# A change to a kernel

A Trainium2 kernel in Tile. Each change is traced through the code before it is run; then its result is given, and at the end why.

## The inputs

From the reference program:

~~~python
D_MODEL = 1024
BATCH = 1
SEQ = 512
DEPTH = 1
GRID_W = 64
CTX_LEN = 256
NA_HEADS = 8
NA_HEAD_DIM = 64
NA_WIDTH = NA_HEADS * NA_HEAD_DIM
NA_KH = 8
NA_KW = 16
NA_QB_W = 16
NA_KB_W = NA_QB_W + NA_KW
NA_NCB = GRID_W // NA_QB_W
HG_HEADS = 4
HG_DK = 128
HG_WIDTH = HG_HEADS * HG_DK
HG_CHUNK = 64
MIX_WIDTH = NA_WIDTH + HG_WIDTH
IN_COLS = 3 * NA_WIDTH + 5 * HG_WIDTH
PEER_HEADS = 8
PEER_NKEYS = 128
PEER_EXPERTS = PEER_NKEYS * PEER_NKEYS
PEER_TOPK = 16
PEER_DQ = 256
PEER_BLOCK = 128
N_MOD = 6
EPS = 1e-6
kernel_name = "hybrid_natten_hgrn2_peer_dit_layer"
_drawn_inputs = setup_inputs
def setup_inputs(seed: int = 0) -> dict:
    key = jax.random.key(seed)
    ks = jax.random.split(key, 18)
    def nrm(k, shape, scale):
        return jax.random.normal(k, shape, jnp.float32) * scale
    return {
        'x': nrm(ks[0], (BATCH, SEQ, D_MODEL), 1.0),
        'c': nrm(ks[1], (BATCH, D_MODEL), 1.0),
        'ctx': nrm(ks[2], (BATCH, CTX_LEN, D_MODEL), 1.0),
        'c_ctx': nrm(ks[3], (D_MODEL,), 1.0),
        'w_mod': nrm(ks[4], (DEPTH, D_MODEL, N_MOD * D_MODEL), 0.5 * D_MODEL ** -0.5),
        'b_mod': nrm(ks[5], (DEPTH, N_MOD * D_MODEL), 0.01),
        'norm1': 1.0 + nrm(ks[6], (DEPTH, D_MODEL), 0.05),
        'norm2': 1.0 + nrm(ks[7], (DEPTH, D_MODEL), 0.05),
        'w_in': nrm(ks[8], (DEPTH, D_MODEL, IN_COLS), D_MODEL ** -0.5),
        'w_out': nrm(ks[9], (DEPTH, MIX_WIDTH, D_MODEL), MIX_WIDTH ** -0.5),
        'na_rpb': nrm(ks[10], (DEPTH, NA_HEADS, 2 * NA_KH - 1, 2 * NA_KW - 1), 0.2),
        'hg_lb': nrm(ks[11], (DEPTH + 1, 2, HG_WIDTH), 1.0),
        'hg_norm': 1.0 + nrm(ks[12], (DEPTH, HG_WIDTH), 0.05),
        'peer_wq': nrm(ks[13], (DEPTH, D_MODEL, PEER_HEADS * PEER_DQ), D_MODEL ** -0.5),
        'peer_keys': nrm(ks[14], (DEPTH, PEER_HEADS, 2, PEER_NKEYS, PEER_DQ // 2), (PEER_DQ // 2) ** -0.5),
        'peer_u': nrm(ks[15], (DEPTH, PEER_EXPERTS, D_MODEL), D_MODEL ** -0.5),
        'peer_v': nrm(ks[16], (DEPTH, PEER_EXPERTS, D_MODEL), PEER_HEADS ** -0.5),
        'norm_f': 1.0 + nrm(ks[17], (D_MODEL,), 0.05),
    }
def setup_inputs(seed=0):
    import zlib
    import numpy as np
    out = dict(_drawn_inputs(seed))
    spreads = {}
    factors = {'ctx': 2.84,
     'b_mod': 5.42,
     'norm1': 5.128,
     'norm2': 18.254,
     'na_rpb': 8.0,
     'hg_lb': 5.21,
     'hg_norm': 6.628}
    for name, (base, spread) in spreads.items():
        noise = np.random.default_rng([zlib.crc32(name.encode()), seed]).standard_normal(out[name].shape)
        drawn = base * np.exp(spread * noise) if base else spread * noise
        out[name] = jnp.asarray(drawn.astype(out[name].dtype))
    for name, factor in factors.items():
        out[name] = (out[name] * factor).astype(out[name].dtype)
    return out
~~~

## The kernel

This version passes the check below. Parts that the changes do not touch are left out, as marked.

~~~python
import itertools
from contextlib import ExitStack
import numpy as np
import concourse.bass as bass
import concourse.tile as tile
from concourse import mybir
from concourse._compat import with_exitstack
from concourse.masks import make_identity
F32 = mybir.dt.float32
F32R = mybir.dt.float32r
F16 = mybir.dt.float16
U32 = mybir.dt.uint32
I32 = mybir.dt.int32
AF = mybir.ActivationFunctionType
ALU = mybir.AluOpType
AX = mybir.AxisListType
PSUM = bass.MemoryType.PSUM
P = 128
D = 1024
KT = D // P
T = 512
TC = 256
NT = T // P
GW = 64
ROWS = T // GW
NAH, NAD = 8, 64
HGH = 4
NL = 7
PH, NK, TOPK = 8, 128, 16
EPS = 1e-6
NEG = -1.0e30
UP = 2.0 ** 62
VBLOCKS = ((0, 1), (2, 3), (4, 5), (6, 7), (1, 4), (3, 6))
WINDOW = ((0, 1), (1, 4), (2, 5), (2, 3))
WTYPE = (0, 1, 1, 2)
def act_tables(tc, name):
    tc.keep_in_program_order(tc.nc.scalar.preload_act_table_set(name))
LN_EXP = "natural_log_exp_and_others"
def split(nc, hi, lo, src, hi_eng=None, lo_eng=None):
    if hi_eng is nc.scalar or hi_eng is None:
        nc.scalar.activation(out=hi, in_=src, func=AF.Copy)
    else:
        hi_eng.tensor_copy(out=hi, in_=src)
    (lo_eng or nc.vector).tensor_tensor(out=lo, in0=src, in1=hi.bitcast(F32), op=ALU.subtract)
def mm3(nc, out, lhs, rhs, n, start=True, stop=True):
    for k in range(n):
        (lh, ll), (rh, rl) = lhs(k), rhs(k)
        nc.tensor.matmul(out=out, lhsT=lh, rhs=rh, start=start and k == 0, stop=False)
        nc.tensor.matmul(out=out, lhsT=lh, rhs=rl, start=False, stop=False)
        nc.tensor.matmul(out=out, lhsT=ll, rhs=rh, start=False, stop=stop and k == n - 1)
def rstd_newton(nc, room, ss, n, eng):
    v, y, t = room
    nc.vector.tensor_scalar(out=v, in0=ss, scalar1=1.0 / n, scalar2=EPS, op0=ALU.mult, op1=ALU.add)
    nc.scalar.activation(out=t, in_=v, func=AF.Ln)
    nc.scalar.activation(out=y, in_=t, func=AF.Exp, scale=-0.5)
    eng.tensor_tensor(out=t, in0=y, in1=y, op=ALU.mult)
    eng.tensor_tensor(out=t, in0=t, in1=v, op=ALU.mult)
    nc.vector.tensor_scalar(out=t, in0=t, scalar1=-0.5, scalar2=1.5, op0=ALU.mult, op1=ALU.add)
    eng.tensor_tensor(out=y, in0=y, in1=t, op=ALU.mult)
    return y
@with_exitstack
def layer(ctx: ExitStack, tc: tile.TileContext, a: dict):
    nc = tc.nc
    const = ctx.enter_context(tc.tile_pool(name="const", bufs=1))
    ident = const.tile([P, P], F32, name="ident")
    make_identity(nc, ident)
    ones = const.tile([P, P], F32, name="ones")
    nc.vector.memset(ones, 1.0)
    cols = const.tile([P, a["cols"].shape[1]], F32, name="cols")
    nc.sync.dma_start(out=cols, in_=a["cols"])
    bmod = cols[:, 0:48]
    n1c, n2c, hgc = cols[:, 48:56], cols[:, 56:64], cols[:, 64:68]
    ccols = cols[:, 68:84].rearrange("p (k c) -> p k c", c=2)
    modx = const.tile([P, 48], F32, name="modx")
    modc = const.tile([P, 16], F32, name="modc")
    s1x = const.tile([P, KT], F32, name="s1x")
    s1c = const.tile([P, KT], F32, name="s1c")
    s2x = const.tile([P, KT], F32, name="s2x")
    proj_pool = tc.tile_pool(name="proj", bufs=1)
    proj = proj_pool.__enter__()
    ff = [proj.tile([P, 4, 512], F32, name=f"ff{d}") for d in range(2)]
    ffc = [proj.tile([P, 2, 512], F32, name=f"ffc{d}") for d in range(2)]
    vi = proj.tile([P, 4, 512], F32, name="vi")
    vic = proj.tile([P, 2, 512], F32, name="vic")
    kna = proj.tile([P, 4, T], F32, name="kna")
    knac = proj.tile([P, 4, TC], F32, name="knac")
    vna = proj.tile([P, 6, 512], F32, name="vna")
    vnac = proj.tile([P, 2, 512], F32, name="vnac")
    qh = proj.tile([P, 4, T], F32, name="qh")
    sg = proj.tile([P, 4, T], F32, name="sg")
    qna = proj.tile([P, 4, T], F32, name="qna")
    dram = ctx.enter_context(tc.tile_pool(name="dram", bufs=1, space=bass.MemoryType.DRAM))
    v_dram = dram.tile([T, 512], F32, name="v_dram")
    input_projection(tc, a, const, ident, ones, cols, bmod, n1c, hgc, ccols, modx, modc, s1x, s1c,
                     ff, ffc, vi, vic, kna, knac, vna, vnac, qh, sg, qna, v_dram)
    right = ExitStack()
    early = right.enter_context(tc.tile_pool(name="early", bufs=2, side="right", reuse_waits="tile"))
    mixp = right.enter_context(tc.tile_pool(name="mixp", bufs=1, side="right", reuse_waits="tile"))
    mix = mixp.tile([P, KT, T], F32, name="mix")
    mixers(tc, a, early, ident, ones, ff, ffc, vi, vic, kna, knac, vna, vnac, qh, sg, qna, mix)
    proj_pool.__exit__(None, None, None)
    h2p = ctx.enter_context(tc.tile_pool(name="h2p", bufs=1, reuse_waits="tile"))
    h2 = [h2p.tile([P, KT, T], F32R, name=f"h2{i}") for i in range(2)]
    hg = h2p.tile([P, D], F32, name="hg")
    xnat = dram.tile([T, D], F32, name="xnat")
    nc.vector.tensor_tensor(out=modx[:, 16:48], in0=modx[:, 16:48], in1=bmod[:, 16:48], op=ALU.add)
    nc.vector.scalar_tensor_tensor(out=s2x, in0=modx[:, 32:40], scalar=1.0, in1=n2c, op0=ALU.add, op1=ALU.mult)
    output_projection(tc, a, ident, ones, modx, s2x, mix, h2, hg, xnat)
    right.close()
    experts(tc, ctx, a, dram, ident, modx, h2, hg, xnat)
def pairs(n):
    return [(x, y) for x in range(n) for y in range(n // (x + 1))]
NEAR, NC_ = len(pairs(8)), len(pairs(TOPK))
WBLK = 32
REP = 4
GSCALE = 2.0 ** 14
ND = NT - 1
GRP = 4
NG = NK // GRP
TD = ND * P
class Retrieval:
    def __init__(self, tc, ctx, a):
        nc = self.nc = tc.nc
        self.tc, self.a = tc, a
        self.pool = lambda c, name, bufs, **kw: c.enter_context(tc.tile_pool(name=name, bufs=bufs, reuse_waits="tile", **kw))
        one = self.pool(ctx, "r1", 1)
        self.top = one.tile([P, NT, PH, TOPK], F32, name="top")
        self.ex = one.tile([P, NT, PH, TOPK], F32, name="ex")
    def top16(self, vals, ids, src):
        nc = self.nc
        rest = self.wk.tile([P, NK], F32, name="rest", bufs=2)[:, 0:src.shape[-1]]
        nc.vector.max(vals[:, 0:8], src)
        nc.vector.max_index(ids[:, 0:8], vals[:, 0:8], src)
        nc.vector.match_replace(rest, vals[:, 0:8], src, -3.0e38)
        nc.vector.max(vals[:, 8:16], rest)
        nc.vector.max_index(ids[:, 8:16], vals[:, 8:16], rest)
    def run(self, h2, step):
        nc, a = self.nc, self.a
        with ExitStack() as ctx:
            w = Weights(self.tc, ctx, a["wq"], WQB, 256)
            wk = self.wk = self.pool(ctx, "rwk", 1)
            ps = self.pool(ctx, "rps", 2, space=PSUM)
            at = wk.tile([P, NC_ + NEAR], F32, name="at")
            nc.scalar.dma_start(out=at, in_=a["at"])
            self.at_all = wk.tile([P, NC_, 8], F16, name="at_all")
            self.at_near = wk.tile([P, NEAR, 8], F16, name="at_near")
            for dst, sl in ((self.at_all, slice(0, NC_)), (self.at_near, slice(NC_, NC_ + NEAR))):
                nc.gpsimd.tensor_copy(out=dst, in_=at[:, sl][:, :, None].to_broadcast(list(dst.shape)))
            ranking = iter(())
            cols = []
            def load(p):
                if p < PH:
                    w.load(p, pin=p > 0)
                    cols.append([w.col(c) for c in range(2)])
            load(0)
            for p in range(PH):
                keys = wk.tile([P, 2, NK], F32, name="keys", bufs=2)
                nc.sync.dma_start(out=keys, in_=a["keys"][:, 2 * p:2 * p + 2])
                s = wk.tile([P, 2, NT, NK], F32, name="score", bufs=2)
                for c in range(2):
                    qp = ps.tile([P, T], F32, name="qp")
                    mm3(nc, qp, cols[p][c], lambda k: tuple(t[:, k] for t in h2), KT)
                    q = wk.tile([P, T], F32, name="q", bufs=2)
                    nc.scalar.activation(out=q, in_=qp, func=AF.Copy)
                    sp = ps.tile([P, NT, NK], F32, name="sp")
                    for m in range(NT):
                        nc.tensor.matmul(out=sp[:, m], lhsT=q[:, m * P:(m + 1) * P], rhs=keys[:, c], start=True, stop=True)
                    if c:
                        load(p + 1)
                    nc.scalar.activation(out=s[:, c], in_=sp, func=AF.Copy)
                if p < PH - 1:
                    step()
                if p % 2 == 0:
                    val = wk.tile([P, NT, 2, 2, TOPK], F32, name="val", bufs=2)
                    idx = wk.tile([P, NT, 2, 2, TOPK], U32, name="idx", bufs=2)
                for m in range(NT):
                    for c in range(2):
                        self.top16(val[:, m, p % 2, c], idx[:, m, p % 2, c], s[:, c, m])
                        next(ranking, None)
                if p % 2:
                    for _ in ranking:
                        pass
                    rows = lambda t: t.rearrange("p m h c k -> p (m h) c k")
                    ranking = self.rank(p - 1, rows(val), rows(idx))
            for _ in ranking:
                pass
    def add_pairs(self, eng, dst, src, n):
        x = at = 0
        while x < n:
            ny = n // (x + 1)
            nx = sum(1 for u in range(x, n) if n // (u + 1) == ny)
            shape = [P, src.shape[1], nx, ny]
            eng.tensor_tensor(out=dst[:, :, at:at + nx * ny].rearrange("p r (x y) -> p r x y", y=ny),
                              in0=src[:, :, 0, x:x + nx][:, :, :, None].to_broadcast(shape),
                              in1=src[:, :, 1, 0:ny][:, :, None, :].to_broadcast(shape), op=ALU.add)
            x, at = x + nx, at + nx * ny
    def rank(self, p, val, idx):
        nc, wk, R = self.nc, self.wk, 2 * NT
        idf = wk.tile([P, R, 2, TOPK], F32, name="idf")
        nc.gpsimd.tensor_scalar(out=idf[:, :, 0], in0=idx[:, :, 0], scalar1=float(NK), scalar2=None, op0=ALU.mult)
        nc.gpsimd.tensor_copy(out=idf[:, :, 1], in_=idx[:, :, 1])
        cand = wk.tile([P, R, NC_], F32, name="cand")
        cide = wk.tile([P, R, NC_], F32, name="cide")
        near = wk.tile([P, R, NEAR], F32, name="near")
        self.add_pairs(nc.vector, cand, val, TOPK)
        yield
        self.add_pairs(nc.gpsimd, near, idf, 8)
        self.add_pairs(nc.gpsimd, cide, idf, TOPK)
        pos = wk.tile([P, R, TOPK], U32, name="pos")
        posf = wk.tile([P, R, TOPK], F16, name="posf")
        sums = [0] * R
        for r in range(R):
            self.top16(self.top[:, r // 2, p + r % 2], pos[:, r], cand[:, r])
            if r % 2:
                yield
        nc.vector.tensor_copy(out=posf, in_=pos)
        late = None
        for r in range(0, R, 2):
            hits = []
            for k0, n, at, e in ((0, NEAR, self.at_near, near), (8, NC_, self.at_all, cide)):
                shape = [P, 2, n, 8]
                hot = wk.tile(shape, F16, name=f"hot{k0}")
                hit = wk.tile(shape, F32, name=f"hit{k0}", bufs=2)
                sl = slice(k0, k0 + 8)
                nc.vector.tensor_tensor(out=hot, in0=at[:, None].to_broadcast(shape),
                                        in1=posf[:, r:r + 2, sl][:, :, None, :].to_broadcast(shape), op=ALU.is_equal)
                eng = nc.vector if p == PH - 2 and (r // 2, k0) in LASTV else nc.gpsimd
                eng.tensor_tensor(out=hit, in0=hot, in1=e[:, r:r + 2][:, :, :, None].to_broadcast(shape), op=ALU.mult)
                hits.append((self.ex[:, r // 2, p:p + 2, sl], hit))
            yield
            for out, hit in late or ():
                nc.vector.tensor_reduce(out=out, in_=hit.rearrange("p h n k -> p h k n"), axis=AX.X, op=ALU.add)
            late = hits
        yield
        for out, hit in late:
            nc.vector.tensor_reduce(out=out, in_=hit.rearrange("p h n k -> p h k n"), axis=AX.X, op=ALU.add)
    def softmax(self, wk):
        nc = self.nc
        top = self.top.rearrange("p m h k -> p (m h) k")
        sm = wk.tile([P, NT * PH], F32, name="sm")
        bc = lambda t: t.to_broadcast([P, NT * PH, TOPK])
        mx = wk.tile([P, NT * PH], F32, name="mx")
        nc.vector.tensor_copy(out=mx, in_=top[:, :, 0])
        nc.vector.tensor_tensor(out=top, in0=top, in1=bc(mx[:, :, None]), op=ALU.subtract)
        nc.scalar.activation(out=top, in_=top, func=AF.Exp)
        nc.vector.tensor_reduce(out=sm, in_=top, axis=AX.X, op=ALU.add)
        nc.vector.reciprocal(out=sm, in_=sm)
        nc.vector.tensor_tensor(out=top, in0=top, in1=bc(sm[:, :, None]), op=ALU.mult)
    def slots(self, m, wk, ps, ident, eT, gw):
        nc = self.nc
        flat = lambda t: t[:, m].rearrange("p h k -> p (h k)")
        sl = slice(m * P, (m + 1) * P)
        eu, ru = (wk.tile([P, P], U32, name=n) for n in ("eu", "ru"))
        rc = wk.tile([P, 2, P], F32, name="rc")
        nc.vector.tensor_copy(out=eu, in_=flat(self.ex))
        t = ps.tile([P, 3, P], F32, name="et", bufs=1)
        for i, (op, imm) in enumerate(((ALU.logical_shift_right, 7), (ALU.bitwise_and, NK - 1))):
            nc.vector.tensor_scalar(out=ru, in0=eu, scalar1=imm, scalar2=None, op0=op)
            nc.vector.tensor_copy(out=rc[:, i], in_=ru)
            nc.tensor.transpose(out=t[:, i], in_=rc[:, i], identity=ident)
        nc.tensor.transpose(out=t[:, 2], in_=flat(self.top), identity=ident)
        times = lambda x: x[:, :, None].to_broadcast([P, P, REP])
        for i in range(2):
            nc.scalar.activation(out=eT[:, i, sl], in_=times(t[:, i]), func=AF.Copy)
        nc.scalar.activation(out=gw[:, 0, sl], in_=times(t[:, 2]), func=AF.Copy, scale=GSCALE)
        nc.vector.scalar_tensor_tensor(out=gw[:, 1, sl], in0=times(t[:, 2]), scalar=GSCALE, in1=gw[:, 0, sl], op0=ALU.mult, op1=ALU.subtract)
class Routing:
    NB, DB = 4, 8
    def __init__(self, tc, ctx, a, ps, eT, g, W):
        nc = self.nc = tc.nc
        pool = lambda name, bufs, **kw: ctx.enter_context(tc.tile_pool(name=name, bufs=bufs, reuse_waits="tile", **kw))
        self.wk, self.st, self.ps = pool("wwk", 3), pool("wst", 2), ps
        self.eT, self.g, self.W = eT, g, W
        raw = self.st.tile([P, NK, WBLK], F32, name="stage").rearrange("p i t -> p (i t)")[:, 0:NK]
        nc.scalar.dma_start(out=raw, in_=a["iota"])
        self.iota = self.wk.tile([P, self.DB, NK], F16, name="iota16", bufs=1)
        nc.vector.tensor_copy(out=self.iota, in_=raw[:, None].to_broadcast([P, self.DB, NK]))
    def block(self, b):
        nc, NB, DB = self.nc, self.NB, self.DB
        stage = self.st.tile([P, NK, WBLK], F32, name="stage")
        runs = lambda x: x.rearrange("p t (n r) -> p t n r", r=REP)
        for g in range(0, WBLK, DB):
            at = b * WBLK + g
            hot, hg = (self.wk.tile([P, 2, DB, NK], F16, name=n) for n in ("hot", "hg"))
            some = lambda x, i: x[:, i, at:at + DB][:, :, None].to_broadcast([P, DB, NK // REP, REP])
            for i in range(2):
                nc.vector.tensor_tensor(out=runs(hot[:, i]), in0=runs(self.iota), in1=some(self.eT, i), op=ALU.is_equal)
            for i in range(2):
                nc.vector.tensor_tensor(out=runs(hg[:, i]), in0=runs(hot[:, 0]), in1=some(self.g, i), op=ALU.mult)
            for h in range(0, DB, NB):
                o = self.ps.tile([P, NB, NK], F32, name="wo")
                for t in range(NB):
                    for i in range(2):
                        nc.tensor.matmul(out=o[:, t], lhsT=hot[:, 1, h + t], rhs=hg[:, i, h + t], start=(i == 0), stop=(i == 1))
                nc.scalar.activation(out=stage[:, :, g + h:g + h + NB].rearrange("p i t -> p t i"), in_=o, func=AF.Copy,
                                     scale=1.0 / GSCALE)
        nc.sync.dma_start(out=self.W[:, :, b].rearrange("g j x -> j g x"), in_=stage.rearrange("j (g i) t -> j g (i t)", i=GRP))
class Activations:
    def __init__(self, tc, ctx, a, h2, ring, ps, dram):
        self.dram, self.spill, self.keep = dram, {}, AHEAD - 2
        self.nc, self.a, self.h2, self.ring, self.ps, self.ub = tc.nc, a, h2, ring, ps, 3
        pool = lambda name, bufs: ctx.enter_context(tc.tile_pool(name=name, bufs=bufs, reuse_waits="tile"))
        self.raw, self.sp = pool("uraw", 2), pool("usp", UBUFS)
        self.done, self.n = {}, 0
        self.lo = [tc.nc.gpsimd]
    def fetch(self, q):
        if q in self.spill:
            t = self.done[q] = self.ring.tile([P, 2, TD], F32, name="act")
            self.nc.sync.dma_start(out=t, in_=self.spill[q])
    def step(self):
        nc, i = self.nc, self.n
        if i == NK:
            return
        self.n += 1
        q, r = divmod(i, 2)
        if r == 0:
            self.pair = self.raw.tile([P, 2, KT, P], F32, name="uraw")
            nc.sync.dma_start(out=self.pair, in_=self.a["uT"][q])
            self.act = self.ring.tile([P, 2, TD], F32, name="act")
        hi = self.sp.tile([P, KT, P], F32R, name="uhi")
        lo = self.sp.tile([P, KT, P], F32R, name="ulo")
        split(nc, hi, lo, self.pair[:, r], lo_eng=self.lo[i % len(self.lo)])
        o = self.ps.tile([P, TD], F32, name="ua", bufs=self.ub)
        hh, hl = (t[:, :, 0:TD] for t in self.h2)
        for k in range(KT):
            nc.tensor.matmul(out=o, lhsT=hi[:, k], rhs=hh[:, k], start=(k == 0), stop=False)
            nc.tensor.matmul(out=o, lhsT=hi[:, k], rhs=hl[:, k], start=False, stop=False)
        for k in range(KT):
            nc.tensor.matmul(out=o, lhsT=lo[:, k], rhs=hh[:, k], start=False, stop=(k == KT - 1))
        nc.scalar.activation(out=self.act[:, r], in_=o, func=AF.Gelu)
        if r == 0:
            return
        if q < self.keep:
            self.done[q] = self.act
            return
        d = self.spill[q] = self.dram.tile([P, 2, TD], F32, name=f"act_{q}")
        nc.scalar.dma_start(out=d, in_=self.act)
def gathered(tc, a, pool, gp, idx, weight, h, acc):
    nc = tc.nc
    dots = pool.tile([P, P], F32, name="dots")
    def rows(src, s):
        t = gp.tile([P, D], F32, name="rows")
        tc.keep_in_program_order(nc.gpsimd.indirect_dma_start(
            out=t[:], out_offset=None, in_=a[src], in_offset=bass.IndirectOffsetOnAxis(ap=idx[:, s:s + 1], axis=0)))
        return t
    def dot(t, s):
        tc.keep_in_program_order(nc.vector.tensor_tensor_reduce(
            out=t, in0=t, in1=h, op0=ALU.mult, op1=ALU.add, scale=1.0, scalar=0.0, accum_out=dots[:, s:s + 1]))
    def gelu(sl):
        tc.keep_in_program_order(nc.scalar.activation(out=dots[:, sl], in_=dots[:, sl], func=AF.Gelu))
        nc.vector.tensor_tensor(out=dots[:, sl], in0=dots[:, sl], in1=weight[:, sl], op=ALU.mult)
    def axpy(t, s):
        if s == 0:
            tc.keep_in_program_order(nc.vector.tensor_scalar(
                out=acc, in0=t, scalar1=dots[:, 0:1], scalar2=None, op0=ALU.mult))
        else:
            tc.keep_in_program_order(nc.vector.scalar_tensor_tensor(
                out=acc, in0=t, scalar=dots[:, s:s + 1], in1=acc, op0=ALU.mult, op1=ALU.add))
    queue = []
    for n in range(2 * P + GLAG):
        if n in (P // 2 + LATE, P + LATE):
            gelu(slice(n - LATE - P // 2, n - LATE))
        if len(queue) == GLAG or n >= 2 * P:
            use, t, s = queue.pop(0)
            use(t, s)
        if n < 2 * P:
            s = n % P
            queue.append((dot, rows("u", s), s) if n < P else (axpy, rows("v", s), s))
        yield
GLAG = 6
LATE = 6
LASTV = ((0, 0), (0, 8), (2, 0), (2, 8))
WQB = 8
AHEAD, UBUFS = 9, 3
RSTEPS, WSTEPS = 3, 3
GAPS = (4, 4)
GMIX, GEND = 3.5, 123
def experts(tc, ctx, a, dram, ident, modx, h2, hg, xnat):
    nc = tc.nc
    pool = lambda c, name, bufs, **kw: c.enter_context(tc.tile_pool(name=name, bufs=bufs, reuse_waits="tile", **kw))
    keep = pool(ctx, "pkeep", 1)
    ring = pool(ctx, "ring", AHEAD)
    wctx = ExitStack()
    ups = pool(wctx, "ups", 1, space=PSUM)
    gate_dram = dram.tile([1, D], F32, name="gate_dram")
    nc.sync.dma_start(out=gate_dram.rearrange("o (k p) -> p (o k)", p=P), in_=modx[:, 40:48])
    W = dram.tile([NG, NK, TD // WBLK, GRP * WBLK], F32, name="W")
    idx = keep.tile([P, P], I32, name="gidx")
    weight = keep.tile([P, P], F32, name="gweight")
    gacc = keep.tile([P, D], F32, name="gacc")
    uctx = ExitStack()
    up = Activations(tc, uctx, a, h2, ring, ups, dram)
    def steps(n):
        for _ in range(n):
            up.step()
    with ExitStack() as c2:
        c2.enter_context(tc.using_default_side("right"))
        ret = Retrieval(tc, c2, a)
        ret.run(h2, lambda: steps(RSTEPS))
        steps(GAPS[0])
        for g in range(2):
            sl = hg[:, g * 512:(g + 1) * 512]
            t = ups.tile([P, 4, P], F32, name="ut")
            for k in range(4):
                nc.tensor.transpose(out=t[:, k], in_=sl[:, k * P:(k + 1) * P], identity=ident)
            nc.scalar.activation(out=sl, in_=t.rearrange("p k d -> p (k d)"), func=AF.Copy)
        one = pool(c2, "w1", 1)
        eT = one.tile([P, 2, TD, REP], F16, name="eT")
        gw = one.tile([P, 2, TD, REP], F16, name="gw")
        ps = pool(c2, "wps", 2, space=PSUM)
        rt = Routing(tc, c2, a, ps, eT, gw, W)
        ret.softmax(one)
        for m in range(ND):
            ret.slots(m, one, ps, ident, eT, gw)
        nc.vector.tensor_copy(out=idx, in_=ret.ex[:, ND].rearrange("p h k -> p (h k)"))
        nc.gpsimd.tensor_copy(out=weight, in_=ret.top[:, ND].rearrange("p h k -> p (h k)"))
        for b in range(TD // WBLK):
            steps(WSTEPS)
            rt.block(b)
        steps(GAPS[1] + up.n % 2)
    wctx.close()
    up.ps = pool(ctx, "ups", 1, space=PSUM)
    up.ub = 2
    with ExitStack() as c2:
        c2.enter_context(tc.using_default_side("right"))
        vp = pool(c2, "vp", 2)
        gather = gathered(tc, a, keep, pool(c2, "grows", GLAG + 2), idx, weight, hg, gacc)
        def more(n):
            for _ in range(n):
                next(gather, None)
        vps = pool(c2, "vps", 1, space=PSUM)
        acc = [vps.tile([P, D], F32, name=f"acc{m}") for m in range(ND)]
        tail = None
        up.lo, up.keep = [nc.vector, nc.gpsimd], NK
        lead = 2 * (AHEAD - 1)
        plain = max(0, up.n - lead)
        rate = (2 * P + GLAG) / (plain + GMIX * (NK - lead - plain) + GEND - NK + lead)
        due = 0.0
        for q in range(AHEAD):
            up.fetch(q)
        for c in range(NK):
            g, i = divmod(c, GRP)
            if i == 0:
                w = vp.tile([P, TD // WBLK, GRP, WBLK], F32, name="w")
                nc.sync.dma_start(out=w.rearrange("j b i t -> j (b i t)"), in_=W[g].rearrange("j b x -> j (b x)"))
            if i % 2 == 0:
                q = c // 2
                up.fetch(q + AHEAD)
                raw = vp.tile([P, 2, D], F32, name="vraw")
                nc.sync.dma_start(out=raw, in_=a["vP"][q])
                wp = w[:, :, i:i + 2]
                rows = lambda t: t.rearrange("j i (b t) -> j b i t", t=WBLK)
                nc.gpsimd.tensor_tensor(out=wp, in0=wp, op=ALU.mult, in1=rows(up.done[q]))
                wh = vp.tile([P, 2, TD], F32R, name="wh")
                wl = vp.tile([P, 2, TD], F32R, name="wl")
                split(nc, rows(wh), rows(wl), wp)
                vs = []
            vh = vp.tile([P, D], F32R, name="vhi", bufs=3)
            vl = vp.tile([P, D], F32R, name="vlo", bufs=3)
            split(nc, vh, vl, raw[:, i % 2])
            vs.append((i % 2, vh, vl))
            mixed = up.n < min(NK, c + lead)
            due += rate * (GMIX if mixed else 1)
            more(int(due))
            due -= int(due)
            if mixed:
                up.step()
            last = c == NK - 1
            if c == NK - 2:
                continue
            for m in range(ND):
                sl = slice(m * P, (m + 1) * P)
                for r, vh, vl in vs:
                    for x, y in ((wh, vh), (wh, vl), (wl, vh)):
                        for d in range(2):
                            nc.tensor.matmul(out=acc[m][:, d * 512:(d + 1) * 512], lhsT=x[:, r, sl], rhs=y[:, d * 512:(d + 1) * 512],
                                             start=(c == 0 and y is vh and x is wh),
                                             stop=(last and r == 1 and x is wl))
            vs = []
            if up.n == NK and tail is None:
                uctx.close()
                tail = pool(uctx, "tail", 2, side="left")
                ends = final_rows(a, nc, tail, gate_dram)
                xs = [tail.tile([P, D], F32, name=f"tx{m}", bufs=1) for m in range(NT)]
                for m in range(NT):
                    nc.sync.dma_start(out=xs[m], in_=xnat[m * P:(m + 1) * P])
                act_tables(tc, LN_EXP)
        more(2 * P + GLAG)
        for m in (ND, *range(ND)):
            finish(nc, a, tail, ends, xs[m], gacc if m == ND else acc[m], m)
    uctx.close()
def final_rows(a, nc, pool, gate_dram):
    rows = [pool.tile([P, D], F32, name=n, bufs=1) for n in ("gate", "nf")]
    for t, src in zip(rows, (gate_dram, a["nf"])):
        nc.gpsimd.dma_start(out=t, in_=src.broadcast_to([P, D]))
    return rows
def finish(nc, a, pool, rows, x, acc, m):
    gate, nf = rows
    sq = pool.tile([P, D], F32, name="tsq")
    v, y, t = (pool.tile([P, 1], F32, name=n) for n in ("tv", "ty", "tt"))
    nc.vector.tensor_tensor(out=sq, in0=acc, in1=gate, op=ALU.mult)
    nc.vector.tensor_tensor(out=x, in0=x, in1=sq, op=ALU.add)
    nc.scalar.activation(out=sq, in_=x, func=AF.Square, accum_out=v)
    nc.vector.tensor_scalar(out=v, in0=v, scalar1=1.0 / D, scalar2=EPS, op0=ALU.mult, op1=ALU.add)
    nc.scalar.activation(out=t, in_=v, func=AF.Ln)
    nc.scalar.activation(out=y, in_=t, func=AF.Exp, scale=-0.5)
    nc.vector.tensor_tensor(out=t, in0=y, in1=y, op=ALU.mult)
    nc.vector.tensor_tensor(out=t, in0=t, in1=v, op=ALU.mult)
    nc.vector.tensor_scalar(out=t, in0=t, scalar1=-0.5, scalar2=1.5, op0=ALU.mult, op1=ALU.add)
    nc.vector.tensor_tensor(out=y, in0=y, in1=t, op=ALU.mult)
    nc.vector.scalar_tensor_tensor(out=x, in0=x, scalar=y, in1=nf, op0=ALU.mult, op1=ALU.mult)
    nc.sync.dma_start(out=a["out"][m * P:(m + 1) * P], in_=x)
class Weights:
    def __init__(self, tc, ctx, src, bufs, n=512):
        self.tc, self.nc, self.src, self.n = tc, tc.nc, src, n
        self.raw = ctx.enter_context(tc.tile_pool(name="wraw", bufs=2, reuse_waits="tile"))
        self.ring = ctx.enter_context(tc.tile_pool(name="wsp", bufs=bufs, reuse_waits="tile"))
    def load(self, b, pin=False, lo_eng=None):
        nc, self.pieces = self.nc, []
        lo_eng = lo_eng or nc.vector
        for q in range(4):
            raw = self.raw.tile([P, 2, self.n], F32, name="raw")
            nc.sync.dma_start(out=raw, in_=self.src[b, :, 2 * q:2 * q + 2])
            hi = self.ring.tile([P, 2, self.n], F32R, name="whi")
            lo = self.ring.tile([P, 2, self.n], F32R, name="wlo")
            copy = nc.scalar.activation(out=hi, in_=raw, func=AF.Copy)
            if pin:
                self.tc.keep_in_program_order(copy)
            lo_eng.tensor_tensor(out=lo, in0=raw, in1=hi.bitcast(F32), op=ALU.subtract)
            self.pieces.append((hi, lo))
        return self
    def col(self, ct):
        pieces = self.pieces
        return lambda k: tuple(t[:, k % 2, ct * P:(ct + 1) * P] for t in pieces[k // 2])
    def full(self):
        pieces = self.pieces
        return lambda k: tuple(t[:, k % 2] for t in pieces[k // 2])
def output_projection(tc, a, ident, ones, modx, s2x, mix, h2, hg, xnat):
    nc = tc.nc
    with ExitStack() as ctx:
        ctx.enter_context(tc.using_default_side("right"))
        w = Weights(tc, ctx, a["w_out"], 5)
        xp = ctx.enter_context(tc.tile_pool(name="xp2", bufs=1, reuse_waits="tile"))
        wk = ctx.enter_context(tc.tile_pool(name="owk", bufs=2, reuse_waits="tile"))
        ps = ctx.enter_context(tc.tile_pool(name="ops", bufs=3, space=PSUM, reuse_waits="tile"))
        xT = xp.tile([P, KT, T], F32, name="xT2")
        ss = ps.tile([P, T], F32, name="oss", bufs=1)
        ms = [xp.tile([P, KT, T], F32R, name=f"ms{i}") for i in range(2)]
        w.load(0)
        nc.sync.dma_start(out=xT, in_=a["xT"])
        for k in range(KT):
            split(nc, ms[0][:, k], ms[1][:, k], mix[:, k])
        for ct in range(KT):
            if ct == 4:
                w.load(1)
            o = ps.tile([P, T], F32, name="oo")
            mm3(nc, o, w.col(ct % 4), lambda k: tuple(t[:, k] for t in ms), KT)
            nc.vector.scalar_tensor_tensor(out=xT[:, ct], in0=o, scalar=modx[:, 16 + ct:17 + ct], in1=xT[:, ct],
                                           op0=ALU.mult, op1=ALU.add)
            sq = (xp if ct == 0 else wk).tile([P, T], F32, name="sq0" if ct == 0 else "sq")
# ... lines 561 to 567 left out
        y = rstd_newton(nc, [xp.tile([P, T], F32, name=f"rs{i}") for i in range(3)], ss, D, nc.vector)
        for m in range(NT):
            for g in range(2):
                t = ps.tile([P, 4, P], F32, name="ot", bufs=2)
                for k in range(4):
                    nc.tensor.transpose(out=t[:, k], in_=xT[:, 4 * g + k, m * P:(m + 1) * P], identity=ident)
                xn = wk.tile([P, 512], F32, name="xn")
                nc.scalar.activation(out=xn, in_=t.rearrange("p k d -> p (k d)"), func=AF.Copy)
                nc.scalar.dma_start(out=xnat[m * P:(m + 1) * P, g * 512:(g + 1) * 512], in_=xn)
        for k in range(KT):
            h = wk.tile([P, T], F32, name="h", bufs=4)
            (nc.gpsimd if k in HMUL else nc.vector).tensor_tensor(out=h, in0=xT[:, k], in1=y, op=ALU.mult)
            nc.scalar.activation(out=h, in_=h, func=AF.Identity, scale=s2x[:, k:k + 1], bias=modx[:, 24 + k:25 + k])
            split(nc, h2[0][:, k], h2[1][:, k], h, hi_eng=nc.scalar if k in HHI else nc.vector, lo_eng=nc.gpsimd if k in HLO else nc.vector)
            nc.gpsimd.tensor_copy(out=hg[:, k * P:(k + 1) * P], in_=h[:, T - P:])
HMUL, HHI, HLO = (4, 6), (2, 4, 6), (1, 3, 5)
def mixers(tc, a, wk0, ident, ones, ff, ffc, vi, vic, kna, knac, vna, vnac, qh, sg, qna, mix):
    nc = tc.nc
    with ExitStack() as ctx:
        ctx.enter_context(tc.using_default_side("right"))
        pool = lambda name, bufs, **kw: ctx.enter_context(tc.tile_pool(name=name, bufs=bufs, reuse_waits="tile", **kw))
        cst = pool("mcst", 1)
        wk = pool("mwk", 2)
        gp = pool("mpg", 3, space=PSUM)
        ps = pool("mps", 2, space=PSUM)
        tree = [cst.tile([P, (NL + 1) * P], F32R, name=f"tree{d}") for d in range(2)]
        after = [wk0.tile([P, P], F32R, name=f"after{d}", bufs=1) for d in range(2)]
        total = wk0.tile([P, 2], F32R, name="total", bufs=1)
        masks = cst.tile([P, 2 * NL, P // 2], U32, name="masks")
        amat = [cst.tile([P, HGH, P], F32, name=f"amat{c}") for c in range(4)]
        wmask = cst.tile([P, 3, 256], F32, name="wmask")
        nc.sync.dma_start(out=wmask, in_=a["wmask"])
        def window_bias(h):
            bias = wk.tile([P, 3, 256], F32, name="bias", bufs=1)
            nc.sync.dma_start(out=bias, in_=a["bias"][h])
            (nc.gpsimd if h else nc.vector).tensor_tensor(out=bias, in0=bias, in1=wmask, op=ALU.add)
            return bias
# ... lines 605 to 611 left out
        def log_f(f):
            t = wk0.tile([P, 512], F32, name="lft")
            g = wk0.tile([P, 512], F32, name="lfg")
            hi = wk0.tile([P, 512], F32R, name="lfh")
            lo = wk0.tile([P, 512], F32R, name="lfl")
            nc.vector.tensor_scalar(out=t, in0=f, scalar1=UP, scalar2=1.0, op0=ALU.mult, op1=ALU.min)
            nc.vector.tensor_scalar(out=g, in0=f, scalar1=1.0 / UP, scalar2=None, op0=ALU.max)
            nc.scalar.activation(out=t, in_=t, func=AF.Ln)
            nc.scalar.activation(out=g, in_=g, func=AF.Ln)
            nc.vector.tensor_tensor(out=g, in0=g, in1=t, op=ALU.add)
            split(nc, hi, lo, g, hi_eng=nc.vector, lo_eng=nc.vector)
            return hi, lo
        def decayed_keys(d, f, hi, lo):
            e = gp.tile([P, 512], F32, name="G")
            nc.tensor.matmul(out=e, lhsT=after[d], rhs=hi, start=True, stop=False)
            nc.tensor.matmul(out=e, lhsT=after[d], rhs=lo, start=False, stop=True)
            x = wk0.tile([P, 512], F32, name="kx", bufs=1)
            nc.scalar.activation(out=x, in_=e, func=AF.Exp)
            kd = wk0.tile([P, 512], F32, name="kd")
            nc.vector.scalar_tensor_tensor(out=kd, in0=f, scalar=1.0, in1=x, op0=ALU.subtract, op1=ALU.mult)
            return kd
        def new_state(d, kd, v, dec, old):
            u = gp.tile([P, HGH, P], F32, name="G")
# ... lines 635 to 637 left out
            s = wk0.tile([P, HGH, P], F32, name=f"state{d}")
# ... lines 639 to 645 left out
        def ctx_state(d, m, hi, lo, s):
            dec = None
            if s is not None:
                t = gp.tile([P, HGH, 2], F32, name="G")
                for h in range(HGH):
                    for i, x in enumerate((hi, lo)):
                        nc.tensor.matmul(out=t[:, h], lhsT=x[:, h * P:(h + 1) * P], rhs=total,
                                         start=(i == 0), stop=(i == 1))
                de = wk0.tile([P, HGH, 2], F32, name="de")
                nc.scalar.activation(out=de, in_=t, func=AF.Exp)
                dec = [de[:, h, 0:1] for h in range(HGH)]
            return new_state(d, decayed_keys(d, ffc[d][:, m], hi, lo), vic[:, m], dec, s)
        def hg_decays(d, c, hi, lo, first, last):
            f = ff[d][:, c]
            def k_transposed(src, bias):
                kp = gp.tile([P, HGH, P], F32, name="G")
                for h in range(HGH):
                    nc.tensor.transpose(out=kp[:, h], in_=src[:, h * P:(h + 1) * P], identity=ident)
                k = wk.tile([P, HGH, P], F32, name="kT", bufs=1)
                nc.scalar.activation(out=k, in_=kp, func=AF.Identity, scale=-1.0, bias=bias)
                return k
            q = qh[:, :, c * P:(c + 1) * P]
            if first:
                fs = wk0.tile([P, 512], F32, name="kx", bufs=1)
                nc.gpsimd.tensor_tensor(out=fs, in0=ff[0][:, c], in1=ff[1][:, c], op=ALU.add)
                k = k_transposed(fs, 2.0)
                g = gp.tile([P, HGH, P], F32, name="G")
# ... lines 673 to 676 left out
            qk = wk.tile([P, NL + 1, HGH, P], F32, name="qk")
            end = P - 1 if d == 0 else 0
            dec = wk.tile([P, HGH], F32, name="dec")
            for g in range(2):
                for h in range(HGH):
                    e = ps.tile([P, 512], F32, name="E")
# ... lines 683 to 697 left out
        def hg_levels(d, c, qk, levels):
            for l in levels:
                g = gp.tile([P, HGH, P], F32, name="G")
                for h in range(HGH):
                    nc.tensor.matmul(out=g[:, h], lhsT=qk[:, l, h], rhs=qk[:, l, h], start=True, stop=True)
                later = lambda t: t.rearrange("p h (b x t) -> p h b x t", x=2, t=1 << l)[:, :, :, 1 - d]
                mask = masks[:, d * NL + l].rearrange("p (b t) -> p b t", t=1 << l)[:, None]
                nc.vector.copy_predicated(later(amat[c]), mask.to_broadcast([P, HGH, 64 >> l, 1 << l]), later(g))
        def hg_read(d, c, state, qk, dec, kd, first):
            o = gp.tile([P, HGH, P], F32, name="G")
# ... lines 708 to 718 left out
        def hg_out(c):
            o = oacc[c].rearrange("p h t -> p (h t)")
            sq = wk0.tile([P, 512], F32, name="kx", bufs=1)
            nc.scalar.activation(out=sq, in_=o, func=AF.Square)
            ss = gp.tile([P, 512], F32, name="G")
            nc.tensor.matmul(out=ss, lhsT=ones, rhs=sq, start=True, stop=True)
            y = rstd_newton(nc, [wk0.tile([P, 512], F32, name=x) for x in ("lft", "lfg", "kd")], ss, P, nc.vector)
            nc.vector.tensor_tensor(out=y, in0=y, in1=o, op=ALU.mult)
            y = y.rearrange("p (h t) -> p h t", h=HGH)
            sl = slice(c * P, (c + 1) * P)
            nc.vector.tensor_tensor(out=mix[:, 4:8, sl], in0=y, in1=sg[:, :, sl], op=ALU.mult)
        def na_scores(h, cb):
# ... lines 731 to 736 left out
            s = ps.tile([P, 512], F32, name="S")
# ... lines 738 to 742 left out
            m = wk.tile([P, 1], F32, name="nm")
            z = wk.tile([P, 1], F32, name="nz")
            nc.vector.tensor_reduce(out=m, in_=s, axis=AX.X, op=ALU.max, negate=True)
            p = wk.tile([P, 512], F32, name="np")
            nc.scalar.activation(out=p, in_=s, func=AF.Exp, bias=m, accum_out=z)
            return h, cb, p, z
        def na_values(h, cb, p, z):
# ... lines 750 to 752 left out
            pt = ps.tile([P, 4, P], F32, name="T", bufs=1)
            for i in range(4):
                nc.tensor.transpose(out=pt[:, i], in_=p[:, i * P:(i + 1) * P], identity=ident)
            pT = wk.tile([P, 4, P], F32, name="npT")
            nc.scalar.activation(out=pT, in_=pt, func=AF.Copy)
            o = gp.tile([P, P], F32, name="G")
# ... lines 759 to 766 left out
        def na():
            if todo:
                pending.append(na_scores(*todo.pop(0)))
            if pending:
                na_values(*pending.pop(0))
# ... lines 772 to 796 left out
def input_projection(tc, a, const, ident, ones, cols, bmod, n1c, hgc, ccols, modx, modc, s1x, s1c,
                     ff, ffc, vi, vic, kna, knac, vna, vnac, qh, sg, qna, v_dram):
    nc = tc.nc
    with ExitStack() as ctx:
        ctx.enter_context(tc.using_default_side("right"))
        pool = lambda name, bufs, **kw: ctx.enter_context(tc.tile_pool(name=name, bufs=bufs, reuse_waits="tile", **kw))
        hc_p = pool("hc", 1)
        hc = [hc_p.tile([P, KT, TC], F32R, name=f"hc{i}") for i in range(2)]
# ... lines 805 to 807 left out
        hx = [hx_p.tile([P, KT, T], F32R, name=f"hx{i}") for i in range(2)]
        w = Weights(tc, ctx, a["w_in"], 5)
        pp = pool("pps", 5, space=PSUM, side="left")
        bank = lambda shape: pp.tile(shape, F32, name="pj")
# ... lines 812 to 817 left out
        sc = lbp.tile([P, KT, 2], F32, name="sc")
# ... lines 819 to 827 left out
        lb = lbp.tile([P, 2, 512], F32, name="lb")
        omlb = lbp.tile([P, 2, 512], F32, name="omlb")
        wms = itertools.cycle([t[:, i:i + 2] for t in (vi, *ff) for i in (0, 2)] + [vna[:, 4:6], *ffc])
        hs = itertools.cycle([vna[:, j] for j in range(4)])
        def mod_columns(g):
            mps = bank([2, 512])
            for h in range(4):
                wm = next(wms)
                nc.sync.dma_start(out=wm, in_=a["wmA"][g, :, 2 * h:2 * h + 2])
                for k in range(2):
                    nc.tensor.matmul(out=mps, lhsT=sc[:, 2 * h + k], rhs=wm[:, k],
                                     start=(h == 0 and k == 0), stop=(h == 3 and k == 1))
            mrow = ev.tile([P, 512], F32, name="ev")[0:2]
            nc.scalar.activation(out=mrow, in_=mps, func=AF.Copy)
            return mrow
        def mod_rows(j):
            wm = flat(next(wms))
            nc.sync.dma_start(out=wm, in_=a["wmB"][j - 4 * MODG])
            for out, t, md in ((flat(qna)[:, 0:D], crows[0], modx), (wm, crows[1], modc)):
                nc.vector.tensor_tensor_reduce(out=out, in0=wm, in1=t, op0=ALU.mult, op1=ALU.add, scale=1.0,
                                               scalar=0.0, accum_out=md[:, j:j + 1])
        def normalise(src, n):
            sums = [kna[:, 2, 0:n], kna[:, 3, 0:n]]
            for k in range(KT):
                i = k // 4
                sq = sums[i] if k % 4 == 0 else next(hs)[:, 0:n]
                nc.scalar.activation(out=sq, in_=src(k), func=AF.Square)
                if k % 4:
# ... lines 856 to 863 left out
        def hidden(src, n, s1, md, dst):
            for k in range(KT):
                h = next(hs)[:, 0:n]
                nc.scalar.activation(out=h, in_=src(k), func=AF.Identity,
                                     scale=s1[:, k:k + 1], bias=md[:, k:k + 1])
                split(nc, dst[0][:, k], dst[1][:, k], h, hi_eng=nc.vector, lo_eng=nc.vector if n == T else nc.gpsimd)
        mrows = [mod_columns(0)]
        norm = normalise(xT, T)
        next(norm)
        lower_bound(nc, lbp, bank, ident, cols[:, 84:100], lb, omlb)
        for j in range(4 * MODG, 16):
            mod_rows(j)
        next(norm, None)
        mrows.append(mod_columns(1))
        mrows.append(mod_columns(2))
        nc.sync.dma_start(out=flat(qna), in_=a["cT"])
        w.load(0, pin=True, lo_eng=nc.gpsimd)
        cn = normalise(cT, TC)
        next(cn)
        next(cn, None)
        mcol = bank([P, MODG * 4, 2])
        for j in range(4 * MODG):
# ... lines 886 to 893 left out
        def gates(b):
            for j in range(8 * b - 16, 8 * b - 8) if 2 <= b < 6 else ():
                wm = next(rows)
                tc.keep_in_program_order(nc.gpsimd.dma_start(out=wm, in_=a["wmB"][16 - 4 * MODG + j]))
                tc.keep_in_program_order(nc.vector.tensor_tensor_reduce(
                    out=wm, in0=wm, in1=crow, op0=ALU.mult, op1=ALU.add, scale=1.0, scalar=0.0,
                    accum_out=modx[:, 16 + j:17 + j]))
        def load(b):
            if b:
                w.load(b, pin=b == 1)
            gates(b - 1)
            return w
        def tok(hh, m):
            return lambda k: tuple(t[:, k, m * P:(m + 1) * P] for t in hh)
        def nat(w, k_outer=False):
            rhs = w.full()
            if k_outer:
                bs = [bank([P, 512]) for _ in range(4)]
                for k in range(KT):
                    for m in range(4):
                        mm3(nc, bs[m], lambda _: tok(hx, m)(k), lambda _: rhs(k), 1, k == 0, k == KT - 1)
                yield from enumerate(bs)
            for m in range(4 if k_outer else 0, 6):
                ps_ = bank([P, 512])
                mm3(nc, ps_, tok(hx, m) if m < 4 else tok(hc, m - 4), rhs, KT)
                yield m, ps_
        def tr(w):
            for ct in range(4):
                ps_ = bank([P, 512])
                mm3(nc, ps_, w.col(ct), lambda k: tuple(t[:, k] for t in hx), KT)
                yield ct, ps_
        for d in range(2):
            for m, ps_ in nat(load(d), d == 0):
                s = ev.tile([P, 512], F32, name="ev")
# ... lines 928 to 932 left out
        nc.gpsimd.tensor_copy(out=crow, in_=crows[0])
        rows = itertools.cycle([row0] + [flat(sg[:, 2 * j:2 * j + 2]) for j in range(2)])
        for m, ps_ in nat(load(2)):
            nc.scalar.activation(out=vi[:, m] if m < 4 else vic[:, m - 4], in_=ps_, func=AF.Copy)
        for ct, ps_ in tr(load(3)):
            s = ev.tile([P, 512], F32, name="ev")
# ... lines 939 to 941 left out
        for m in range(2):
            ps_ = bank([P, 512])
            mm3(nc, ps_, tok(hc, m), w4.full(), KT)
            kn = ev.tile([P, 512], F32, name="ev")
# ... lines 946 to 955 left out
        for m, ps_ in nat(load(5)):
# ... lines 957 to 959 left out
            vn = ev.tile([P, 512], F32, name="ev")
# ... lines 961 to 966 left out
        for ct, ps_ in tr(load(6)):
            s = ev.tile([P, 512], F32, name="ev")
# ... lines 969 to 976 left out
MODG = 3
def lower_bound(nc, pool, bank, ident, z, lb, omlb):
    t = [pool.tile([P, 8], F32, name=f"lb{i}") for i in range(5)]
# ... lines 980 to 995 left out
def hg_constants():
# ... lines 997 to 1000 left out
    for l in range(NL):
        mid = (x >> (l + 1) << (l + 1)) + (1 << l)
        right = x >= mid
        tree[0, :, l] = np.where(right, (j >= mid) & (j <= x), (j > x) & (j < mid))
        tree[1, :, l] = np.where(right, (j >= mid) & (j < x), (j >= x) & (j < mid))
        m = (j >> (l + 1) == x >> (l + 1)) & (j < mid) & right
        masks[l], masks[NL + l] = m[:, right[0]], m.T[:, ~right[0]]
    tree[0, :, NL], tree[1, :, NL] = j <= x, j >= x
    after = np.stack([j > x, j < x]).astype(np.float32)
    return tree.reshape(2, P, -1), after, np.ascontiguousarray(masks.transpose(1, 0, 2))
def window_bias(rpb):
    r, c = (v.reshape(P, 1) for v in np.divmod(np.arange(P), 16))
    bias, mask = [], []
    for qc0, w0, order in ((0, 0, (0, 1, 2, 3)), (16, 8, (1, 2, 0, 3)), (48, 32, (0, 1, 2, 3))):
        b, rk, ck = (v.reshape(1, 256) for v in np.unravel_index(np.arange(256), (4, 8, 8)))
        kc = w0 + np.array(order)[b] * 8 + ck
        qc = qc0 + c
        start = np.clip(qc - 8, 0, GW - 16)
        bias.append(rpb[:, rk - r + 7, np.clip(kc - qc + 15, 0, 30)])
        mask.append(np.where((kc >= start) & (kc < start + 16), 0.0, NEG))
    return np.ascontiguousarray(np.stack(bias, 2)), np.stack(mask, 1).astype(np.float32)
def layout(x, c, ctx, c_ctx, w_mod, b_mod, norm1, norm2, w_in, w_out, na_rpb, hg_lb, hg_norm,
# ... lines 1023 to 1038 left out
    o["wq"] = wtile(peer_wq[0], 256)
    o["keys"] = f(peer_keys[0].reshape(2 * PH, NK, P).transpose(2, 0, 1))
    o["iota"] = f(np.broadcast_to(np.arange(NK, dtype=np.float32), (P, NK)))
    far = pairs(TOPK)
    o["at"] = f(np.broadcast_to(np.array([*range(NC_), *(far.index(t) for t in pairs(8))], np.float32), (P, NC_ + NEAR)))
    o["uT"] = f(peer_u[0].reshape(NK // 2, 2, P, KT, P).transpose(0, 4, 1, 3, 2))
    o["vP"] = f(peer_v[0].reshape(NK // 2, 2, P, D).transpose(0, 2, 1, 3))
    o["u"] = f(peer_u[0])
    o["v"] = f(peer_v[0])
# ... lines 1048 to 1051 left out
def kernel(**inputs):
    import concourse.bacc as bacc
    from concourse.bass_utils import run_bass_kernel_spmd
    nc = bacc.Bacc("TRN2", target_bir_lowering=False, num_devices=1)
    arrays = layout(**{k: np.asarray(v) for k, v in inputs.items()})
    aps = {n: nc.dram_tensor(n, t.shape, mybir.dt.from_np(t.dtype), kind="ExternalInput").ap() for n, t in arrays.items()}
    aps["out"] = nc.dram_tensor("out", (T, D), F32, kind="ExternalOutput").ap()
    with tile.TileContext(nc) as tc:
        layer(tc, aps)
    r = run_bass_kernel_spmd(nc, [arrays], core_ids=[0])
    return r.results[0]["out"].reshape(1, T, D)
~~~

## The check

Each version is built for the chip and then run in the instruction-level simulator with its race detector on. The run must end, and the outputs must be finite and agree with the reference within bounds. A version can fail by a data race, a semaphore race, a deadlock, NaN or inf, wrong values, a read of memory that it has not written, or a refusal by the build. The simulator fills memory that was never written with NaN and refuses most reads of bytes that still belong to an earlier tile. Tile gives a tile its slot at its first write; tiles of one tag take their slots in the order in which the code first writes them, while other ready work may be reordered; a deadlock over slots is found when the kernel is built.

## Change 1, to the kernel above

~~~diff
--- before.py
+++ after.py
@@ -269,7 +269,7 @@
     def __init__(self, tc, ctx, a, ps, eT, g, W):
         nc = self.nc = tc.nc
         pool = lambda name, bufs, **kw: ctx.enter_context(tc.tile_pool(name=name, bufs=bufs, reuse_waits="tile", **kw))
-        self.wk, self.st, self.ps = pool("wwk", 3), pool("wst", 2), ps
+        self.wk, self.st, self.ps = pool("wwk", 2), pool("wst", 2), ps
         self.eT, self.g, self.W = eT, g, W
         raw = self.st.tile([P, NK, WBLK], F32, name="stage").rearrange("p i t -> p (i t)")[:, 0:NK]
         nc.scalar.dma_start(out=raw, in_=a["iota"])
@@ -367,13 +367,14 @@
             s = n % P
             queue.append((dot, rows("u", s), s) if n < P else (axpy, rows("v", s), s))
         yield
-GLAG = 6
+GLAG = 5
 LATE = 6
 LASTV = ((0, 0), (0, 8), (2, 0), (2, 8))
 WQB = 8
 AHEAD, UBUFS = 9, 3
 RSTEPS, WSTEPS = 3, 3
 GAPS = (4, 4)
+WGATHER = 3
 GMIX, GEND = 3.5, 123
 def experts(tc, ctx, a, dram, ident, modx, h2, hg, xnat):
     nc = tc.nc
@@ -393,9 +394,10 @@
     def steps(n):
         for _ in range(n):
             up.step()
+    right = ExitStack()
     with ExitStack() as c2:
         c2.enter_context(tc.using_default_side("right"))
-        ret = Retrieval(tc, c2, a)
+        ret = Retrieval(tc, right, a)
         ret.run(h2, lambda: steps(RSTEPS))
         steps(GAPS[0])
         for g in range(2):
@@ -404,6 +406,12 @@
             for k in range(4):
                 nc.tensor.transpose(out=t[:, k], in_=sl[:, k * P:(k + 1) * P], identity=ident)
             nc.scalar.activation(out=sl, in_=t.rearrange("p k d -> p (k d)"), func=AF.Copy)
+        gather = gathered(tc, a, keep, pool(right, "grows", GLAG + 2), idx, weight, hg, gacc)
+        slots = itertools.count()
+        def more(n):
+            for _ in range(n):
+                next(slots)
+                next(gather, None)
         one = pool(c2, "w1", 1)
         eT = one.tile([P, 2, TD, REP], F16, name="eT")
         gw = one.tile([P, 2, TD, REP], F16, name="gw")
@@ -417,6 +425,8 @@
         for b in range(TD // WBLK):
             steps(WSTEPS)
             rt.block(b)
+            if b:
+                more(WGATHER)
         steps(GAPS[1] + up.n % 2)
     wctx.close()
     up.ps = pool(ctx, "ups", 1, space=PSUM)
@@ -424,17 +434,13 @@
     with ExitStack() as c2:
         c2.enter_context(tc.using_default_side("right"))
         vp = pool(c2, "vp", 2)
-        gather = gathered(tc, a, keep, pool(c2, "grows", GLAG + 2), idx, weight, hg, gacc)
-        def more(n):
-            for _ in range(n):
-                next(gather, None)
         vps = pool(c2, "vps", 1, space=PSUM)
         acc = [vps.tile([P, D], F32, name=f"acc{m}") for m in range(ND)]
         tail = None
         up.lo, up.keep = [nc.vector, nc.gpsimd], NK
         lead = 2 * (AHEAD - 1)
         plain = max(0, up.n - lead)
-        rate = (2 * P + GLAG) / (plain + GMIX * (NK - lead - plain) + GEND - NK + lead)
+        rate = (2 * P + GLAG - next(slots)) / (plain + GMIX * (NK - lead - plain) + GEND - NK + lead)
         due = 0.0
         for q in range(AHEAD):
             up.fetch(q)
@@ -488,6 +494,7 @@
         more(2 * P + GLAG)
         for m in (ND, *range(ND)):
             finish(nc, a, tail, ends, xs[m], gacc if m == ND else acc[m], m)
+    right.close()
     uctx.close()
 def final_rows(a, nc, pool, gate_dram):
     rows = [pool.tile([P, D], F32, name=n, bufs=1) for n in ("gate", "nf")]
~~~

### Trace

1. The diff, hunk by hunk.
 - `pool("wwk", 2)`: Routing work pool goes from 3 to 2 slots for tags `hot` and `hg`; `iota16` keeps `bufs=1`.
 - `GLAG = 5`: the gather queue depth, the loop length 2*P+GLAG and the `grows` pool size (GLAG+2 = 7) change. `WGATHER = 3` is new.
 - `right = ExitStack()`; Retrieval's pool `r1` (`top`, `ex`) moves from `c2` to `right`, so it outlives the first block.
 - `gather`, `slots`, `more` are created before `w1`; pool `grows` is entered on `right`.
 - `if b: more(WGATHER)` in the block loop.
 - The later definitions of `gather`/`more` are removed; `rate` subtracts `next(slots)`.
 - `right.close()` after the second block.

2. Pool nesting. In the first block the entries are `r1` (on `right`), then `run`'s inner pools, closed on return, then `grows` (on `right`), `w1`, `wps`, `wwk`, `wst` (on `c2`). The default side is "right" throughout. Leaving `c2` closes `wst`, `wwk`, `wps`, `w1` and restores the default side. `r1` and `grows` lie below those, so a stack order holds. The second block then enters `vp` above them, and closes it before `right.close()`. Last in, first out is kept. `uctx` (`uraw`, `usp`) and `tail` are on the left. At `uctx.close()` the left top is `usp`, `uraw`, while `ctx` received only a PSUM pool, `ups`, in between. The outer `layer` also has a variable `right`, but it is another function's local. No break in nesting.

3. Does `gathered` start with valid operands? It is a generator: `dots = pool.tile(...)` runs at the first `next`, in pool `keep`, which is open to the end. `idx`, `weight` are written before the loop: `nc.vector.tensor_copy(out=idx, in_=ret.ex[:, ND]...)` and `nc.gpsimd.tensor_copy(out=weight, ...)`. The first `more` comes at b = 1, after both. `hg` is transposed by the `g` loop through `ups` and rewritten by `nc.scalar.activation(out=sl, ...)` earlier. Every operand has a writer ahead in code order, so tile dependencies cover it.

4. The queue by hand. n = 0..4 append dot rows; at n = 5 the queue length is 5, so dot 0 is popped, then row 5 is appended. Live rows: 5 queued plus one in use, within 7 slots. `gelu` fires at n = P//2+LATE = 70 on slice(0, 64): dots 0..63 needed. By n = 70, before its pop, pops have occurred at n = 5..69, that is s = 0..64. Done. At n = 134 the slice is 64..128: pops up to n = 133 cover s = 128, the first axpy. Is that too early for gelu?

5. Following it. At n = 133 the pop is entry number 133-5 = 128, which is `(axpy, rows("v",0), 0)`. It reads `dots[:, 0:1]`, which belongs to the first half, gelu'd at n = 70 and multiplied by `weight` there. The second gelu, at n = 134, handles dots 64..127; the last dot, s = 127, popped at n = 132. The axpy for s = 64 pops at n = 197. Both halves are ready before use. With GLAG = 6 the axpy of s = 0 pops at n = 134 exactly after gelu. GLAG ≤ LATE suffices. The final loop: n from 256 to 260 pops 5 entries; total 261 = 2*128+5. Closed.

6. Counting `more`. TD = 384, WBLK = 32, so b runs 0..11; `more(3)` runs 11 times = 33 advances. `next(slots)` in `rate` returns 33, the count so far. rate = (261-33)/(...). The final `more(2 * P + GLAG)` drains any remainder, and `next(gather, None)` tolerates exhaustion. In the routing phase n reaches 32, short of 70, so no Gelu is issued there; the Scalar engine's Gelu from `step` and Copy are unaffected.

7. Program-order pins. Indirect DMA on the Pool queue and `tensor_tensor_reduce` on Vector carry `keep_in_program_order`. During routing no other pinned instruction is seen: Retrieval's pinned copies in `w.load` come earlier. Could pins and slots close a cycle? `rows` s needs one of the 7 slots free; the release of row s-7 needs dot s-7, written earlier in code, as dot s-6 is popped in the same trip as row s-1 (pop entry n-5 precedes row n). Pinned order within one `more` call of routing: on Pool gather n after gather n-1; on Vector dot n after dot n-1. Besides its pin, dot depends on its gather and on `hg`, both written earlier in code. All edges point backward.

8. `wwk` at 2 slots. In `block`, each g takes one `hot` and one `hg` as tuple generator: `for n in ("hot", "hg")`, separate tags. First writes: hot by `is_equal`, then hg by `mult`. Slot k waits for the matmuls of g-2, which read `hot[:, 1, h+t]` and `hg[:, i, h+t]`. Those wait on `wo`, 2 buffers, drained by the Scalar copy into `stage`. All are earlier in code, so the wait resolves. Routing creation: `iota16` is first written before; `stage` slot unaffected.

9. Space on the right, per partition. Routing block: `hot` = 2*8*128*2 = 4096 bytes, `hg` likewise; dropping one buffer each saves 8192. `grows` adds 7*4096 = 28672. Net growth 20480 during routing. Totals there.
 Left: `const`: ident 512, ones 512, cols ≥ 400, modx 192, and small tiles; about 2.0 KiB with padding. `h2p`: 2*16384+4096 = 36864. `keep`: idx 512, weight 512, gacc 4096, dots 512 = 5632. `ring`: 9*2*384*4 = 27648. `uraw`: 2*8192 = 16384. `usp`: 2 tags*3*4096 = 24576. Sum without const 111104.
 Right: `r1`: top and ex each 4*8*16*4 = 2048, 4096. `grows` 28672. `w1`: eT and gw each 2*384*4*2 = 6144, 12288; sm, mx 128 each; eu, ru 512 each; rc 1024: 14592. `wwk`: 16384 + iota16 2048 = 18432. `wst`: 2*128*32*4 = 32768. Sum 98560.
 Total 209664, plus const near 2 KiB: about 211.7 thousand bytes. The limit of about 208 KiB is about 212,800.

10. This is within 5 KiB, so `const` in bytes: ident 512, ones 512, cols at least 100 columns = 400, modx 192, modc 64, s1x, s1c, s2x 32 each: 1776. Padded at 32-byte units, 400 becomes 416, giving 1792. Total 211456, under about 212,800 by about 1,300. `cols` holds slices up to 84:100; its real width sits in `layout`, left out, though 100 is the highest slice printed. `input_projection` is passed `const`; its left-out lines could place a tile there, unknown. Before the change the total was 190976.

11. Second block: `vp`: w 2*12*4*32*4 = 12288; vraw 16384; wh, wl 2*3072 each = 12288; vhi, vlo 3*4096 each = 24576: 65536. Right adds `r1` 4096 and `grows` 28672: 98304. Left before `uctx.close` 112896. Total 211200, also under about 212,800. Formerly `grows` was 8*4096 = 32768 without `r1`: 211200 as well. So GLAG = 5 exactly pays for `r1`, and the passing code already fits this total. That confirms room for at least 211200; routing now needs 211456, 256 bytes more.

12. Is 256 bytes decisive? sm and mx are [P, 32] F32, 128 bytes each; they make that difference. The budget of about 212,800 leaves about 1,300 spare on the printed figures. Tail after `uctx.close`: tx 16384, gate/nf 8192, tsq 8192 = 32768 plus smalls at 384, against 40960 freed. Fits.

13. PSUM: in routing, `ups` and `wps` are unchanged; gathers use no PSUM. DMA reads DRAM `u`/`v` into SBUF, legal on Pool. `tensor_tensor_reduce` inputs `t`, `h` both start at partition 0, same quadrant.

14. Weighing: no ordering fault was found. The riskiest access is the early gather reading `idx`, closed by the copy ahead of the loop; the residual risk is the narrow space sum. The forecast is a pass.

Verdict before the run: it passes the check (chance of passing: 82 in 100).

### Result

The version passed the check. It also gave the right result on a Trainium2 chip.

## Why change 1 passed

A near version was refused by the build:

~~~text
ValueError: Not enough space for pool "rwk" with 36.8125 kb per partition, max_allocated=0 in MemoryType.SB. There was 25.59375 kb per partition left
  Pool allocated at kernel.py:125
  line 1066, in kernel: layer(tc, aps)
~~~

From that version to this one:

~~~diff
--- before.py
+++ after.py
@@ -270,5 +270,5 @@
         nc = self.nc = tc.nc
         pool = lambda name, bufs, **kw: ctx.enter_context(tc.tile_pool(name=name, bufs=bufs, reuse_waits="tile", **kw))
-        self.wk, self.st, self.ps = pool("wwk", 3), pool("wst", 2), ps
+        self.wk, self.st, self.ps = pool("wwk", 2), pool("wst", 2), ps
         self.eT, self.g, self.W = eT, g, W
         raw = self.st.tile([P, NK, WBLK], F32, name="stage").rearrange("p i t -> p (i t)")[:, 0:NK]
@@ -368,5 +368,5 @@
             queue.append((dot, rows("u", s), s) if n < P else (axpy, rows("v", s), s))
         yield
-GLAG = 6
+GLAG = 5
 LATE = 6
 LASTV = ((0, 0), (0, 8), (2, 0), (2, 8))
@@ -381,5 +381,4 @@
     pool = lambda c, name, bufs, **kw: c.enter_context(tc.tile_pool(name=name, bufs=bufs, reuse_waits="tile", **kw))
     keep = pool(ctx, "pkeep", 1)
-    grows = pool(ctx, "grows", GLAG + 2)
     ring = pool(ctx, "ring", AHEAD)
     wctx = ExitStack()
@@ -396,13 +395,8 @@
         for _ in range(n):
             up.step()
-    gather = gathered(tc, a, keep, grows, idx, weight, hg, gacc)
-    slots = itertools.count()
-    def more(n):
-        for _ in range(n):
-            next(slots)
-            next(gather, None)
+    right = ExitStack()
     with ExitStack() as c2:
         c2.enter_context(tc.using_default_side("right"))
-        ret = Retrieval(tc, c2, a)
+        ret = Retrieval(tc, right, a)
         ret.run(h2, lambda: steps(RSTEPS))
         steps(GAPS[0])
@@ -413,4 +407,10 @@
                 nc.tensor.transpose(out=t[:, k], in_=sl[:, k * P:(k + 1) * P], identity=ident)
             nc.scalar.activation(out=sl, in_=t.rearrange("p k d -> p (k d)"), func=AF.Copy)
+        gather = gathered(tc, a, keep, pool(right, "grows", GLAG + 2), idx, weight, hg, gacc)
+        slots = itertools.count()
+        def more(n):
+            for _ in range(n):
+                next(slots)
+                next(gather, None)
         one = pool(c2, "w1", 1)
         eT = one.tile([P, 2, TD, REP], F16, name="eT")
@@ -495,4 +495,5 @@
         for m in (ND, *range(ND)):
             finish(nc, a, tail, ends, xs[m], gacc if m == ND else acc[m], m)
+    right.close()
     uctx.close()
 def final_rows(a, nc, pool, gate_dram):
~~~

The tightest risk was SBUF room, and the rule comes from the message: a pool must fit in what is left per partition when it opens.

The near version opened `grows = pool(ctx, "grows", GLAG + 2)` before `ring`, so 8 × 4 KiB = 32 KiB stayed taken while `ret.run` opened `rwk`. That pool needs 36.8125 KiB and 25.59375 was left, 11.21875 short. Cutting `GLAG` to 5 alone would give back 4 KiB, still short (not run).

Here `pool(right, "grows", GLAG + 2)` is entered after `ret.run`, when the exited stack inside `run` has freed `rwk`. With no `grows`, `rwk` would see about 57.59 KiB.

The later peaks then have to fit about 208 KiB. By count, three `wwk` buffers would add 8192 bytes to routing's 211456, and `GLAG = 6` would add 4096 to the second block's 211200. Both exceed about 212,800, so `pool("wwk", 2)` and `GLAG = 5` are likely needed too (not run).

`Retrieval(tc, right, a)` puts `r1` below `grows` on one stack, so closing `c2` frees only pools above both. The early gathers read `idx` after the copy that precedes the block loop; `weight` is first read by the gelu step at trip 70. `GLAG` 5 still leaves dot 127 popped at trip 132, before the gelu at trip 134.

The trace in hindsight. The forecast was right. Steps 2 and 9 to 11 decided it: `grows` opens only after `run`'s pools have closed, and both later phases fit on the printed sizes. Step 12's "smalls at 384" is false: three [P, 1] tags with two buffers at the trace's 32 byte padding make 192 bytes. Step 10 rested on the left-out width of `cols` and on left-out tiles of `const`; against a limit of about 212,800, the near message agrees with its figure, and the spare of about 1,300 stands. The pass settles that the routing phase fits. No step summed the retrieval phase itself, though step 2's ordering means `grows` adds nothing there.

To carry over. When a pool's lifetime is lengthened to start work earlier, sum the space in every phase it now spans, and open it after the largest temporary pools have closed. Check also that pools on the same side still close last in, first out.
